# A change to a kernel

A Trainium2 kernel in raw Bass. Each change is traced through the code before it is run; then its result is given, and at the end why.

## The inputs

From the reference program:

~~~python
D_MODEL = 1024
BATCH = 1
SEQ = 1024
DEPTH = 1
CHUNK = 64
Q_BLOCK = 128
HEAD_DIM = 64
N_HEADS_A = 8
N_HEADS_B = 8
IDX_HEADS = 8
IDX_DIM = 64
TOPK_MAX = 256
ROPE_DIM = HEAD_DIM // 4
ROPE_THETA = 500000.0
N_GROUPS = 4
EXPERTS_PER_GROUP = 8
N_EXPERTS = N_GROUPS * EXPERTS_PER_GROUP
TOPK_IN_GROUP = 2
D_EXPERT = 512
EXPERT_BLOCK = 128
RMS_EPS = 1e-6
NEG_INF = -1e30
ATTN_SCALE = HEAD_DIM ** -0.5
IDX_SCALE = IDX_DIM ** -0.5
W_IN_SPLITS = (N_HEADS_A * HEAD_DIM, HEAD_DIM, HEAD_DIM, IDX_HEADS * IDX_DIM, IDX_DIM, IDX_HEADS,
               N_HEADS_B * HEAD_DIM, N_HEADS_B * HEAD_DIM, N_HEADS_B * HEAD_DIM, N_HEADS_B,
               D_MODEL, D_MODEL)
W_IN_COLS = sum(W_IN_SPLITS)
kernel_name = 'hybrid_dsa_fox_hiermoe_adaln_block'
_drawn_inputs = setup_inputs
def setup_inputs(seed: int = 0) -> dict:
    key = jax.random.key(seed)
    ks = jax.random.split(key, 24)
    L, D = DEPTH, D_MODEL
    def nrm(k, shape, scale):
        return jax.random.normal(k, shape, jnp.float32) * scale
    x = nrm(ks[0], (BATCH, SEQ, D), 1.0)
    c = nrm(ks[1], (BATCH, D), 1.0)
    start = jax.random.randint(ks[2], (BATCH, 1), 0, 64, dtype=jnp.int32) * CHUNK
    positions = (start + jnp.arange(SEQ, dtype=jnp.int32)[None, :]).astype(jnp.int32)
    return {
        'x': x,
        'c': c,
        'positions': positions,
        'w_mod': nrm(ks[3], (L, D, 6 * D), D ** -0.5),
        'b_mod': nrm(ks[4], (L, 6 * D), 0.02),
        'g_mix': 1.0 + nrm(ks[5], (L, D), 0.02),
        'w_in': nrm(ks[6], (L, D, W_IN_COLS), D ** -0.5),
        'b_forget': 2.0 + nrm(ks[7], (L, N_HEADS_B), 0.5),
        'w_out_a': nrm(ks[8], (L, N_HEADS_A * HEAD_DIM, D), (N_HEADS_A * HEAD_DIM) ** -0.5),
        'w_out_b': nrm(ks[9], (L, N_HEADS_B * HEAD_DIM, D), (N_HEADS_B * HEAD_DIM) ** -0.5),
        'w_out': nrm(ks[10], (L, D, D), D ** -0.5),
        'g_ffn': 1.0 + nrm(ks[11], (L, D), 0.02),
        'w_group': nrm(ks[12], (L, D, N_GROUPS), D ** -0.5),
        'b_group': nrm(ks[13], (L, N_GROUPS), 0.01),
        'w_router': nrm(ks[14], (L, D, N_EXPERTS), D ** -0.5),
        'b_router': nrm(ks[15], (L, N_EXPERTS), 0.01),
        'w_e_gate': nrm(ks[16], (L, N_EXPERTS, D, D_EXPERT), D ** -0.5),
        'w_e_up': nrm(ks[17], (L, N_EXPERTS, D, D_EXPERT), D ** -0.5),
        'w_e_down': nrm(ks[18], (L, N_EXPERTS, D_EXPERT, D), D_EXPERT ** -0.5),
        'g_final': 1.0 + nrm(ks[19], (D,), 0.02),
    }
def setup_inputs(seed=0):
    import zlib
    import numpy as np
    out = dict(_drawn_inputs(seed))
    spreads = {}
    factors = {'b_group': 6.754, 'b_router': 4.293, 'g_final': 2.839}
    for name, (base, spread) in spreads.items():
        noise = np.random.default_rng([zlib.crc32(name.encode()), seed]).standard_normal(out[name].shape)
        drawn = base * np.exp(spread * noise) if base else spread * noise
        out[name] = __import__('jax').numpy.asarray(drawn.astype(out[name].dtype))
    for name, factor in factors.items():
        out[name] = (out[name] * factor).astype(out[name].dtype)
    return out
~~~

## The kernel

This version passes the check below. Parts that the changes do not touch are left out, as marked.

~~~python
from contextlib import ExitStack
import numpy as np
import concourse.bass as bass
from concourse import mybir
F32 = mybir.dt.float32
F32R = mybir.dt.float32r
BF16 = mybir.dt.bfloat16
I32 = mybir.dt.int32
ALU = mybir.AluOpType
ACT = mybir.ActivationFunctionType
AX = mybir.AxisListType
ds = bass.ds
P = 128
D = 1024
S = 1024
KT = D // P
TT = S // P
HD = 64
# ... lines 19 to 24 left out
TOPK = 256
NG, EPG = 4, 8
# ... lines 27 to 33 stand in the diff
NX = DQ // P
NH_T = FQ // P
AHEAD = 2 * NT
SETS = 3
# ... lines 38 to 43 stand in the diff
C_QA, C_KA, C_VA, C_QI, C_KI, C_WI = 0, 512, 576, 640, 1152, 1216
C_QB, C_KB, C_VB, C_F, C_GA, C_GB = 1224, 1736, 2248, 2760, 2768, 3792
P_KI, P_WI, P_KA, P_VA, P_F, P_N = 0, 64, 72, 136, 200, 208
B0 = TOPK // P
NSB = TT - B0
# ... lines 49 to 53 left out
N_B, N_U = PAIRS * TT, 2 * PAIRS * TT
# ... lines 55 to 71 left out
        self.sem, self.n, self.i, self.per, self.n0 = sem, 0, None, 0, 0
    def up(self, ins, by=1):
        ins.then_inc(self.sem, by)
        self.n += by
        return self.now()
# ... lines 77 to 79 left out
        self.i, self.per, self.n0 = i, per, self.n
# ... lines 81 to 84 left out
def build(nc, x, c, positions, w_mod, b_mod, g_mix, w_in, b_forget, w_out_a, w_out_b, w_out, g_ffn,
          w_group, b_group, w_router, b_router, w_e_gate, w_e_up, w_e_down, g_final, out):
    w_in_v = w_in[0].rearrange("(t p) n -> p t n", p=P)
# ... lines 88 to 96 stand in the diff
            return ctx.enter_context(nc.sbuf_tensor(name, shape, dt))
        def sem(name):
            return ctx.enter_context(nc.semaphore(name))
# ... lines 100 to 103 left out
        with nc.sbuf_tensor("arena", [P, 51 * U], F32) as arena:
            pass
        rounded = [sb(f"rounded{u}", [P, U], F32R) for u in range(51)]
        def at(u, n, shape=None):
            a = arena[:, int(u * U):int(u * U) + n]
            if shape is not None:
                names = " ".join(f"a{k}" for k in range(len(shape)))
                a = a.rearrange(f"p ({names}) -> p {names}", **{f"a{k}": s for k, s in enumerate(shape)})
            return a
        ps = ctx.enter_context(nc.psum_tensor("ps", [P, 8, 512], F32))
        used = [0]
# ... lines 115 to 128 left out
        rstd = sm(TT)
# ... lines 130 to 139 left out
        acc = [at(49, U), at(50, U)] + [at(45 + j, U) for j in range(4)]
# ... lines 141 to 163 left out
        assert used[0] - late >= TT * (NG + NE)
        invf = sm(HALF)
        posi = sm(TT).bitcast(I32)
        cumT = at(36, U)
        sc = at(16, MTOT)
        bias = [[at(u, U) for u in s] for s in ((21, 22), (25, 29))]
        raw = [[at(u, U) for u in s] for s in ((23, 24), (27, 28))]
        vall = [at(u, U, [TT, P]) for u in (42, 12)]
        wB = [at(u, U, [KT, P]) for u in (11, 13, 41)]
        lg_b = [[at(u, U) for u in s] for s in ((30, 31), (32, 33), (34, 35), (36, 14))]
# ... lines 174 to 179 stand in the diff
        nmax = sm(16)
# ... lines 181 to 183 left out
        qaT = at(21, 4 * U, [4, S])
# ... lines 185 to 190 stand in the diff
        mT = at(16, 8 * U, [KT, S])
        wout = at(26, 8 * U, [KT, D])
# ... lines 193 to 196 left out
        x1 = at(0, 8 * U, [TT, D])
        ytmp = [at(42 + z, U) for z in range(2)]
        sqj = at(44, 512).bitcast(BF16)
        h2 = [at(49 + z, U) for z in range(2)]
        h2T = [at(24 + z, U, [KT, P]) for z in range(2)]
        wgr = at(44.5, KT * (NG + NE), [KT, NG + NE])
        bgr = ones[:, 0:NG + NE]
        lgt = small[:, late:late + TT * (NG + NE)].rearrange("p (t e) -> p t e", t=TT)
        doff = [26 * U]
        def dsp(n, shape=None):
            a = at(doff[0] / U, n, shape)
# ... lines 208 to 211 left out
        key4, oh4, ex4 = (dsp(TT * NG, [TT, NG]) for _ in range(3))
        ein, key8 = (dsp(TT * EPG, [TT, EPG]) for _ in range(2))
        oh8 = [dsp(TT * EPG, [TT, EPG]) for _ in range(2)]
        em = dsp(TT * NE, [TT, NE])
        ohe = [dsp(TT * NE, [TT, NE]) for _ in range(2)]
        mb = dsp(TT * NE // 2).bitcast(BF16).rearrange("q (t e) -> q t e", t=TT)
        mx = dsp((TT + 1) * NE // 2).bitcast(BF16).rearrange("q (t e) -> q t e", t=TT + 1)
        strict = dsp(P // 2).bitcast(BF16)
        oneb = dsp(P // 2).bitcast(BF16)
        nbi, nbf, pst, pend = (dsp(NE) for _ in range(4))
        i4, i8 = dsp(NG), dsp(EPG)
# ... lines 223 to 229 left out
        assert doff[0] <= 33.5 * U, doff[0] / U
        table = at(33.5, ROWS * 4, [ROWS, 4]).bitcast(I32)
        run_end, run_at, run_len = (upper[:, k * NE:(k + 1) * NE].bitcast(I32) for k in range(3))
        n_used = upper[:, 3 * NE:3 * NE + 1].bitcast(I32)
        w_gu = [at(u, 8 * U, [2, KT, FE]) for u in (8, 16, 0)]
        w_dn = [at(u, 4 * U, [FE // P, D]) for u in (34, 38, 28)]
        xg = [at(42 + q * DQ / U, DQ) for q in range(AHEAD)]
        xT = at(24, DQ, [NX, P])
        ye = [at(24.5 + z / 2, DQ) for z in range(2)]
        sg = [at(25.5 + z / 4, FQ) for z in range(2)]
        xrow = at(27, DQ)
        gu = at(26, FQ)
        hid = at(26.25, FQ)
        hidT = at(26.5, FQ, [NH_T, P])
# ... lines 244 to 249 stand in the diff
        mbc_ok = sem("mbc_ok")
# ... lines 251 to 261 left out
        x1_ok = sem("x1_ok")
# ... lines 263 to 270 left out
        r_in = sem("r_in")
        lg_ps = sem("lg_ps")
# ... lines 273 to 278 stand in the diff
        d_e = sem("d_e")
# ... lines 280 to 285 left out
        wgu_in = [sem(f"wgu_in{c}") for c in range(SETS)]
        wdn_in = [sem(f"wdn_in{c}") for c in range(SETS)]
# ... lines 288 to 290 left out
        xg_in = [sem(f"xg_in{q}") for q in range(AHEAD)]
# ... lines 292 to 298 left out
        ht_ps = sem("ht_ps")
        ht_ok = sem("ht_ok")
        down_ps = sem("down_ps")
        ye_ok = sem("ye_ok")
        y_out = [sem(f"y_out{z}") for z in range(2)]
        y_all = sem("y_all")
        f_sq = sem("f_sq")
        f_ms = sem("f_ms")
        f_rt = sem("f_rt")
        f_ok = sem("f_ok")
        out_ok = sem("out_ok")
        win_ok = sem("win_ok")
# ... lines 311 to 330 left out
        x_in = [sem(f"x_in{t}") for t in range(TT)]
# ... lines 332 to 377 left out
        def _(sp):
            sp.dma_start(cT, c.rearrange("o (t p) -> p (o t)", p=P), allow_slow_non_contiguous=True).then_inc(c_in, 16)
            sp.dma_start(bmod, b_mod[0, 0:2 * D].rearrange("(t p) -> p t", p=P), allow_slow_non_contiguous=True).then_inc(c_in, 16)
            sp.dma_start(gmix, g_mix[0].rearrange("(t p) -> p t", p=P), allow_slow_non_contiguous=True).then_inc(c_in, 16)
            sp.dma_start(posi, positions[0].rearrange("(t p) -> p t", p=P), allow_slow_non_contiguous=True).then_inc(c_in, 16)
            sp.dma_start(bfb, b_forget[0:1, :].to_broadcast([P, NH])).then_inc(c_in, 16)
            for n in range(2):
                sp.dma_start(wslot[n], w_mod_v[:, :, n * 512:(n + 1) * 512]).then_inc(mod_in[n], 16)
            for t in range(TT):
                sp.dma_start(xs[:, t, :], x_v[t]).then_inc(x_in[t], 16)
# ... lines 388 to 391 left out
            for a, b, n in ((C_KI, P_KI, 72), (C_KA, P_KA, 128), (C_F, P_F, NH)):
                sp.dma_start(wsmall[:, :, b:b + n], w_in_v[:, :, a:a + n], allow_slow_non_contiguous=True).then_inc(wi_in[0], 16)
# ... lines 394 to 405 left out
            for kt in range(0, KT, 2):
                sp.dma_start((at(8, 3 * U, [6, 512]) if kt < 6 else at(50, U, [2, 512]))[:, kt % 6:kt % 6 + 2, :],
# ... lines 408 to 411 left out
            def bias_rows(p):
                for z in range(2):
                    sp.dma_start(bias[p % 2][z], cum_d[2 * p + z:2 * p + z + 1, :].to_broadcast([P, S])).then_inc(row_in[p % 2], 16)
            def weights_b(p, j):
                col = (C_QB, C_KB, C_VB)[j] + p * P
                sp.dma_start(wB[j], w_in_v[:, :, col:col + P]).then_inc(wb_in[j], 16)
# ... lines 418 to 423 stand in the diff
                    weights_b(p + 1, j)
# ... lines 425 to 431 left out
            for q in range(4):
                sp.dma_start(bmb[:, q, :], b_mod[0:1, (2 + q) * D:(3 + q) * D].to_broadcast([P, D])).then_inc(bmb_in, 16)
            sp.dma_start(gffn, g_ffn[0:1, :].to_broadcast([P, D])).then_inc(bmb_in, 16)
            def weights_o(m, z):
                sp.dma_start(wO[z][0], w_in_v[:, :, ds(m * P + C_GA, P)]).then_inc(wo_in[z], 16)
# ... lines 437 to 443 stand in the diff
                for z in range(2):
# ... lines 445 to 447 left out
            for k in range(4):
# ... lines 449 to 451 left out
                    sp.wait_ge(g_ps, 2 * KT)
# ... lines 453 to 477 stand in the diff
            sp.dma_start(gfin, g_final.rearrange("(o n) -> o n", o=1).to_broadcast([P, D])).then_inc(gf_in, 16)
# ... lines 479 to 481 left out
            sp.wait_ge(x1_out, 16 * (TT + 1))
            sp.wait_ge(sq2_ok, TT)
            weights_gu(2, 2)
            sp.wait_ge(table_ok, 1)
# ... lines 486 to 504 stand in the diff
            sp.wait_ge(out_ok, 16 * TT)
        @block.gpsimd
        def _(pool):
            chain = Tally(pool_chain)
            def link(ins):
                pool.wait_ge(pool_chain, chain.up(ins))
            for j in range(HALF):
                pool.memset(invf[:, j:j + 1], float(np.float32(THETA) ** np.float32(-2 * j / ROPE))).then_inc(freq_ok, 1)
            for b in range(NSB):
                pool.memset(wm[:, b:b + 1], float(WB[B0 + b] - TOPK + 1)).then_inc(freq_ok, 1)
# ... lines 515 to 525 left out
            for t in range(TT):
# ... lines 527 to 533 left out
                chain.up(pool.tensor_copy(va[:, t, :], kraw[t % 2][:, P_VA:P_VA + HD]))
                chain.up(pool.tensor_scalar(wi[:, t, :], kraw[t % 2][:, P_WI:P_WI + NH], float(np.float32(NH ** -0.5)), None, ALU.mult))
# ... lines 536 to 541 stand in the diff
            for n in range(N_B):
# ... lines 543 to 552 left out
            pool.wait_ge(x1_ok, 2 * TT)
# ... lines 554 to 556 left out
            chain.up(pool.iota(i4, [[1, NG]], base=0, channel_multiplier=0, allow_small_or_imprecise_dtypes=True))
            chain.up(pool.iota(i8, [[1, EPG]], base=0, channel_multiplier=0, allow_small_or_imprecise_dtypes=True))
# ... lines 559 to 561 left out
            link(pool.iota(tokf, [[0, 2], [P * NT, TT]], base=0, channel_multiplier=NT, allow_small_or_imprecise_dtypes=True))
# ... lines 563 to 566 left out
            def gather(b, q):
                pool.tensor_copy(idx_g[q], table[:, ds(b, 1), 0]).then_inc(idxg_ok, 1)
                pool.wait_ge(idxg_ok, b + 1)
                pool.sem_inc(stand, 1)
                pool.indirect_dma_start(xg[q], None, h2_q, bass.IndirectOffsetOnAxis(idx_g[q], 0)).then_inc(xg_in[q], 16)
            def scatter_rows(b, q):
                pool.tensor_copy(idx_s[q], table[:, ds(b, 1), 1:3].rearrange("p o f -> p (o f)")).then_inc(idxs_ok, 1)
            pool.wait_ge(table_ok, 1)
            for q in range(AHEAD):
                gather(q, q)
            for q in range(2):
                scatter_rows(q, q)
# ... lines 579 to 584 stand in the diff
                    with pool.If(b < used):
                        pool.wait_ge(xg_ok, b + 1)
                        pool.sem_inc(stand, 1)
                        gather(b + AHEAD, q)
                        pool.wait_ge(y_out[z], 8 * AHEAD * i + 16 * (q // 2))
                        pool.sem_inc(stand, 1)
# ... lines 591 to 599 stand in the diff
            pool.sem_inc(y_all, 1)
        @block.scalar
        def _(act):
            act.wait_ge(c_in, 80)
            act.activation(sil, cT, ACT.Exp, scale=-1.0).then_inc(silu_e, 1)
            for t in range(TT):
                act.wait_ge(x_in[t], 16)
# ... lines 607 to 610 left out
            act.activation(rstd, ssq, ACT.Sqrt).then_inc(sqrt_ok, 1)
# ... lines 612 to 615 left out
            for n in range(0, 16, 2):
                act.wait_ge(xt_ps, n + 1)
                kt, half = n // 2, n % 2
                act.activation(hT[:, kt, half * 512:(half + 1) * 512], ps[:, n % 7, :], ACT.Identity,
# ... lines 620 to 652 left out
            def pj_evac(p, g):
                act.wait_ge(pj_ps, 6 * p + g + 1)
                j, half = g // 2, g % 2
# ... lines 656 to 685 left out
            def qa_turned(i):
                k, t = qa_turn_at(i), TILES[i]
                act.wait_ge(t_done, k + 1)
# ... lines 689 to 694 stand in the diff
                act.activation(h_hi[kt], hT[:, kt, :], ACT.Copy).then_inc(hhi_ok, 1)
# ... lines 696 to 722 left out
            def high_w(slot, n_in):
                act.wait_ge(wo_in[slot], n_in)
                for g in range(2):
                    act.activation(w_hi[slot][g], wO[slot][g].rearrange("q t n -> q (t n)"), ACT.Copy).then_inc(whi_ok, 1)
# ... lines 727 to 742 left out
            for t in range(TT + 1):
                if t < TT:
                    act.wait_ge(x1_ok, 2 * t + 2)
                    if t >= 1:
                        act.wait_ge(sq2_ok, t)
                    act.activation(sqj, x1[:, t, :], ACT.Square, accum_out=ssq[:, t:t + 1]).then_inc(sq2_ok, 1)
                    act.wait_ge(ms2_ok, t + 1)
                    act.activation(rstd[:, t:t + 1], ssq[:, t:t + 1], ACT.Sqrt).then_inc(sqrt2_ok, 1)
# ... lines 751 to 761 left out
            used = act.value_load(n_used[0:1, :], min_val=1, max_val=BLOCKS)
            def xt_copy(b):
                act.wait_ge(rows_ps, b + 1)
                act.activation(xT.rearrange("q a n -> q (a n)"), ps[:, 0, 0:DQ], ACT.Copy).then_inc(xt_c, 1)
            def gate_exp(b, z):
                act.wait_ge(gu_ps, b + 1)
                act.activation(sg[z], ps[:, 2, 0:FQ], ACT.Exp, scale=-1.0).then_inc(gexp_e, 1)
            def hid_turned(b):
                act.wait_ge(ht_ps, b + 1)
                act.activation(hidT.rearrange("q a n -> q (a n)"), ps[:, 4, 0:FQ], ACT.Copy).then_inc(ht_ok, 1)
            def row_copy(q, n):
                act.wait_ge(xg_in[q], n)
                act.activation(xrow, xg[q], ACT.Copy).then_inc(xg_ok, 1)
# ... lines 775 to 780 left out
            with act.Fori(0, BLOCKS // AHEAD) as i:
                for q in range(AHEAD):
                    b, z = AHEAD * i + q, q % 2
                    with act.If(b < used):
                        hid_turned(b)
                    with act.If(b + 1 < used):
                        act.wait_ge(hid_ok, b + 1)
                        gate_exp(b + 1, 1 - z)
                        xt_copy(b + 2)
# ... lines 790 to 796 stand in the diff
                act.wait_ge(f_ms, t + 1)
                act.activation(rstd[:, t:t + 1], ssq[:, t:t + 1], ACT.Sqrt).then_inc(f_rt, 1)
        @block.tensor
        def _(pe):
# ... lines 801 to 803 left out
            for n in range(16):
                kt, half = n // 2, n % 2
                if n >= 7:
                    pe.wait_ge(xt_act if (n - 7) % 2 == 0 else xt_dve, (n - 7) // 2 + 1)
                for j in range(4):
                    t = 4 * half + j
# ... lines 810 to 850 left out
            for n in range(0, N_IU, 2):
# ... lines 852 to 855 left out
                for a in range(0, w, 512):
                    e = min(a + 512, w)
                    for z in range(2):
                        half = slice(z * HD, (z + 1) * HD)
# ... lines 860 to 863 left out
            def pj_group(p, g):
                j, half = g // 2, g % 2
# ... lines 866 to 879 left out
            def scores(n):
# ... lines 881 to 890 left out
                for a in range(0, WB[b], 512):
                    e = min(a + 512, WB[b])
                    for z in range(2):
                        half = slice(z * HD, (z + 1) * HD)
# ... lines 895 to 950 left out
            def modulate(n):
# ... lines 952 to 954 left out
                else:
                    pe.wait_ge(mbc_ok, n)
                pe.matmul(ps[:, 7, :], ones[:], acc[2 + n // 2][:, (n % 2) * 512:(n % 2 + 1) * 512], start=True, stop=True).then_inc(mbc_ps, 1)
            for n in range(-2, N_U):
# ... lines 959 to 973 left out
                elif n >= N_U - TT:
# ... lines 975 to 981 stand in the diff
                    slot, half = z // 2, z % 2
                    w = wO[slot]
                    if half == 0:
                        pe.wait_ge(wo_in[slot], 64 * i + 64)
                    pe.wait_ge(mg_done, 4 * i + z + 1)
                    tok = slice(half * 512, (half + 1) * 512)
                    for g in range(2):
                        for kt in range(4):
                            m = pe.matmul(ps[:, 4 * half + 2 + g, :], w[2 + g][:, kt, :], oT[g][kt][:, tok], start=kt == 0, stop=kt == 3)
                    m.then_inc(yab_ps, 1)
                    if half == 0:
                        pe.wait_ge(wlo_ok, 4 * i + z + 2)
                    pe.wait_ge(hlo_ok, KT)
                    for g in range(2):
                        for kt in range(KT):
                            rows = slice(kt * P, (kt + 1) * P)
                            w_h, h_h = w_hi[slot][g][:, rows], h_hi[kt][:, tok]
# ... lines 999 to 1002 left out
            for t in range(TT + 2):
# ... lines 1004 to 1022 left out
                if t >= 2:
                    u = t - 2
                    if u == 0:
                        pe.wait_ge(r_in, 64)
# ... lines 1027 to 1029 left out
                    for kt in range(KT):
                        m = pe.matmul(ps[:, 6, 0:NG + NE], h2T[u % 2][:, kt, :], wgr[:, kt, :], start=kt == 0, stop=kt == KT - 1)
# ... lines 1032 to 1035 left out
            pe.matmul(ps[:, 0, 0:TT * NE], strict, mb.rearrange("q t e -> q (t e)"), start=True, stop=False)
            pe.matmul(ps[:, 0, 0:TT * NE], oneb, mxf[:, 0:TT * NE], start=False, stop=True)
            pe.matmul(ps[:, 1, 0:NE], oneb, mxf[:, TT * NE:], start=True, stop=True).then_inc(rank_ps, 1)
# ... lines 1039 to 1041 left out
                m = pe.matmul(ps[:, 2, 0:3 * ROWS], in_slot[:, j, :], in_block[:, j].rearrange("q f b -> q (f b)"), start=j == 0, stop=j == 2 * TT - 1)
            m.then_inc(table_ps, 1)
# ... lines 1044 to 1050 stand in the diff
            def gate_up(c, chunks):
# ... lines 1052 to 1058 stand in the diff
                pe.wait_ge(hid_ok, b + 1)
# ... lines 1060 to 1063 left out
            def down(b, c, loaded):
                pe.wait_ge(wdn_in[c], loaded)
                pe.wait_ge(ht_ok, b + 1)
                pe.wait_ge(ye_ok, b + 1)
                for k in range(FE // P):
                    for o in range(NT):
                        m = pe.matmul(ps[o * TB:(o + 1) * TB, 5, 0:DQ], hidT[:, k % NH_T, k // NH_T * TB:(k // NH_T + 1) * TB],
                                      w_dn[c][:, k, o * DQ:(o + 1) * DQ], start=k == 0, stop=k == FE // P - 1)
# ... lines 1072 to 1084 left out
            def expert(e, c, i, before):
                first = 0 if before is None else pe.value_load(run_at[0:1, ds(e, 1)], min_val=1, max_val=BLOCKS)
                blocks = pe.value_load(run_len[0:1, ds(e, 1)], min_val=1, max_val=RUN)
                pe.wait_ge(wgu_in[c], 32 * i + 32)
# ... lines 1089 to 1107 left out
            used = pe.value_load(n_used[0:1, :], min_val=1, max_val=BLOCKS)
# ... lines 1109 to 1111 left out
        def _(dve):
            chain = Tally(dve_chain)
            def link(ins):
                dve.wait_ge(dve_chain, chain.up(ins))
# ... lines 1116 to 1149 left out
            dve.tensor_scalar(ssq, ssq, 1.0 / D, EPS, ALU.mult, ALU.add).then_inc(ms_ok, 1)
            dve.wait_ge(sqrt_ok, 1)
            link(dve.reciprocal(rstd, rstd))
            for t in range(TT):
                dve.tensor_scalar(xs[:, t, :], xs[:, t, :], rstd[:, t:t + 1], None, ALU.mult).then_inc(xn_ok, 1)
# ... lines 1155 to 1166 left out
            for n in range(1, 16, 2):
                dve.wait_ge(xt_ps, n + 1)
                kt, half = n // 2, n % 2
# ... lines 1170 to 1294 left out
            def out_a(n):
# ... lines 1296 to 1302 stand in the diff
                    chain.up(dve.tensor_scalar(scb[b], scb[b], sigma[:, b:b + 1], None, ALU.mult))
# ... lines 1304 to 1307 left out
            def choose(b):
                w, thr = WB[B0 + b], thr_bits[:, b:b + 1]
# ... lines 1310 to 1314 left out
            def rope_a(i):
# ... lines 1316 to 1319 left out
                cs = cos2[:, t].rearrange("p a b -> p (a b)").unsqueeze(1)
                sn = sin2[:, t].rearrange("p a b -> p (a b)").unsqueeze(1)
                chain.up(dve.tensor_tensor(tq[:, 0], q, cs.to_broadcast([P, NH, ROPE]), ALU.mult))
                link(dve.tensor_tensor(tq[:, 1], q, sn.to_broadcast([P, NH, ROPE]), ALU.mult))
# ... lines 1324 to 1326 left out
            for n, b in CHOOSE_AT.items():
                parts.setdefault(n, []).append(lambda b=b: choose(b - B0))
            def modulate(n):
                if n == 0:
# ... lines 1331 to 1339 stand in the diff
                dve.tensor_tensor(h_lo[kt], hT[:, kt, :], h_hi[kt].bitcast(F32), ALU.subtract).then_inc(hlo_ok, 1)
            def low_w(slot, n):
                for g in range(2):
                    dve.wait_ge(whi_ok, n + g + 1)
                    dve.tensor_tensor(w_lo[slot][g], wO[slot][g].rearrange("q t n -> q (t n)"), w_hi[slot][g].bitcast(F32), ALU.subtract).then_inc(wlo_ok, 1)
# ... lines 1345 to 1349 left out
            for n in range(-2, N_U):
# ... lines 1351 to 1360 left out
                half = len(todo) // 2 if n + 2 < N_B else 0
# ... lines 1362 to 1394 left out
            dve.wait_ge(r_in, 64)
            def route_in(u):
                dve.wait_ge(lg_ps, u + 1)
                dve.tensor_tensor(lgt[:, u, :], ps[:, 6, 0:NG + NE], bgr, ALU.add).then_inc(lg_ok, 1)
            for t in range(TT):
                for n in range(2):
                    cols = slice(n * 512, (n + 1) * 512)
                    dve.wait_ge(y_ps, 2 * t + n + 1)
                    if t >= 2:
                        dve.wait_ge(x1_ok, 2 * (t - 2) + n + 1)
                    dve.tensor_tensor(ytmp[t % 2][:, cols], ps[:, 2 * (t % 2) + n, :], gt1[:, cols], ALU.mult).then_inc(yt_ok, 1)
                    if n == 0:
                        dve.wait_ge(x_in[t], 32)
                    dve.wait_ge(yt_ok, 2 * t + n + 1)
                    dve.tensor_tensor(x1[:, t, cols], x1[:, t, cols], ytmp[t % 2][:, cols], ALU.add).then_inc(x1_ok, 1)
                dve.wait_ge(sq2_ok, t + 1)
                dve.tensor_scalar(ssq[:, t:t + 1], ssq[:, t:t + 1], 1.0 / D, EPS, ALU.mult, ALU.add).then_inc(ms2_ok, 1)
                dve.wait_ge(sqrt2_ok, t + 1)
                link(dve.reciprocal(rstd[:, t:t + 1], rstd[:, t:t + 1]))
# ... lines 1414 to 1420 stand in the diff
            route_in(TT - 2)
# ... lines 1422 to 1424 left out
            grp, exl = lgt[:, :, 0:NG], lgt[:, :, NG:NG + NE]
            def first_of_max(vals, n, top, key, iota, onehot):
                link(dve.tensor_reduce(top, vals, AX.X, ALU.max))
                link(dve.tensor_tensor(key, vals, top.unsqueeze(2).to_broadcast([P, TT, n]), ALU.is_equal))
                link(dve.scalar_tensor_tensor(key, key, -2.0 * n, iota.unsqueeze(1).to_broadcast([P, TT, n]), ALU.mult, ALU.add))
                link(dve.tensor_reduce(kmin, key, AX.X, ALU.min))
# ... lines 1431 to 1446 stand in the diff
            link(dve.tensor_tensor(mb, ohe[0], ohe[1], ALU.add))
# ... lines 1448 to 1453 left out
            link(dve.tensor_reduce(pgr, ex4, AX.X, ALU.add))
# ... lines 1455 to 1460 left out
            link(dve.tensor_scalar(nbi.bitcast(I32), ps[:, 1, 0:NE], float(TB - 1), None, ALU.add))
            link(dve.tensor_scalar(nbi.bitcast(I32), nbi.bitcast(I32), TB.bit_length() - 1, None, ALU.logical_shift_right))
# ... lines 1463 to 1507 left out
            used = dve.value_load(n_used[0:1, :], min_val=1, max_val=BLOCKS)
            def silu(b, z):
                dve.wait_ge(gexp_e, b + 1)
                taken = chain.up(dve.tensor_copy(gu, ps[:, 2, 0:FQ]))
                plus = chain.up(dve.tensor_scalar(sg[z], sg[z], 1.0, None, ALU.add))
                dve.wait_ge(dve_chain, taken)
                dve.tensor_tensor(gu, gu, ps[:, 2, FQ:2 * FQ], ALU.mult).then_inc(gu_free, 1)
# ... lines 1515 to 1520 left out
            with dve.Fori(0, BLOCKS // AHEAD) as i:
                chain.enter(i, AHEAD * 3)
                for q in range(AHEAD):
                    b, z = AHEAD * i + q, q % 2
                    with dve.If(b + 1 < used):
                        dve.wait_ge(hid_ok, b + 1)
                        silu(b + 1, 1 - z)
                    with dve.If(b < used):
                        dve.wait_ge(down_ps, b + 1)
                        dve.wait_ge(idxs_ok, b + 1)
                        dve.wait_ge(y_out[z], 8 * AHEAD * i + 16 * (q // 2))
                        dve.scalar_tensor_tensor(ye[z], ps[:, 5, 0:DQ], idx_s[q][:, 1:2].bitcast(F32), gt2q,
                                                 ALU.mult, ALU.mult).then_inc(ye_ok, 1)
# ... lines 1534 to 1540 stand in the diff
                dve.reciprocal(rstd[:, t:t + 1], rstd[:, t:t + 1]).then_inc(yt_ok, 1)
                dve.wait_ge(yt_ok, 2 * TT + t + 1)
                dve.scalar_tensor_tensor(x1[:, t, :], x1[:, t, :], rstd[:, t:t + 1], gfin, ALU.mult, ALU.mult).then_inc(f_ok, 1)
_INS = ['x', 'c', 'positions', 'w_mod', 'b_mod', 'g_mix', 'w_in', 'b_forget', 'w_out_a', 'w_out_b', 'w_out', 'g_ffn',
        'w_group', 'b_group', 'w_router', 'b_router', 'w_e_gate', 'w_e_up', 'w_e_down', 'g_final']
_OUTS = [((1, S, D), 'float32')]
# ... lines 1547 to 1564 left out
~~~

## The check

Each version is built for the chip and then run in the instruction-level simulator with its race detector on. The run must end, and the outputs must be finite and agree with the reference within bounds. A version can fail by a data race, a semaphore race, a deadlock, NaN or inf, wrong values, a read of memory that it has not written, or a refusal by the build. The simulator fills memory that was never written with NaN and refuses most reads of bytes that still belong to an earlier tile. The race detector takes semaphore waits and drains, with what follows from them, as order. Queue order serves between TensorE's matmuls and transposes, except in the row-tile case below; on another engine it does not order a compute instruction's write after an earlier compute instruction's read, whatever the distance. It also counts as data races, when nothing orders them, two engines on one PSUM bank and 32-partition quadrant, reads included; two matmuls from different row tiles of one tiling mode into one bank and quadrant; and two Pool instructions in which different Q7 cores both read or both write the same 16 partitions, the cores being counted from each operand's start partition. A wait on an engine's compute instruction covers its earlier compute instructions. Most reads of SBUF or PSUM bytes last written under another tensor's name are refused, padding included.

## Change 1, to the kernel above

~~~diff
--- before.py
+++ after.py
@@ -27,7 +27,7 @@
 NE = NG * EPG
 FE = 512
 NSEL = 2
-NT = 2
+NT = 4
 TB = P // NT
 DQ = D // NT
 FQ = FE // NT
@@ -38,6 +38,7 @@
 BLOCKS = (S * NSEL // TB + NE + AHEAD - 1) // AHEAD * AHEAD
 RUN = S // TB
 ROWS = BLOCKS + AHEAD
+ORDER = [g * EPG + e for e in range(EPG) for g in range(NG)]
 EPS = 1e-6
 NEG = -1e30
 U = 1024
@@ -88,9 +89,9 @@
     w_mod_v = w_mod[0].rearrange("(t p) n -> p t n", p=P)
     x_v = x[0].rearrange("(t p) d -> t p d", p=P)
     h2_d = nc.dram_tensor("h2_rows", (S, D), F32).ap()
-    y_d = nc.dram_tensor("sum_rows", (S + P, D), F32).ap()
+    y_d = [nc.dram_tensor(f"sum_rows{z}", (S + P, D), F32).ap() for z in range(2)]
     h2_q = h2_d.rearrange("s (q d) -> (s q) d", q=NT)
-    y_q = y_d.rearrange("s (q d) -> (s q) d", q=NT)
+    y_q = [y.rearrange("s (q d) -> (s q) d", q=NT) for y in y_d]
     cum_d = nc.dram_tensor("cum_rows", (NH, S), F32).ap()
     with ExitStack() as ctx:
         def sb(name, shape, dt=F32):
@@ -174,6 +175,7 @@
         lg_a = [[at(u, U) for u in s] for s in ((30, 31), (34, 34.5), (32, 33), (35, 35.5))]
         pT_b = [at(43 + j / 2, 512) for j in range(4)]
         pT_a = [at(u, 512) for u in (36, 36.5, 14, 14.5)]
+        zeros = at(15, 512)
         oT = [[at(u, U) for u in (25, 27, 28, 29)], [at(37 + p, U) for p in range(PAIRS)]]
         junk = [at(49 + j / 2, 512).bitcast(BF16) for j in range(2)]
         eqt, pre, selt = at(11, U), at(13, U), at(42, U)
@@ -185,6 +187,7 @@
         bmb = at(8, 4 * U, [4, D])
         gffn = at(12, U)
         gt1, sh2, a2, gt2 = acc[2:6]
+        sh2_p = at(13, U)
         wO = [[at(8 + 3 * z, U, [KT, P]), at(9 + 3 * z, U, [KT, P]), at(10 + 3 * z, 512, [4, P]), at(10.5 + 3 * z, 512, [4, P])]
               for z in range(2)]
         eg = [at(34 + z, U) for z in range(2)]
@@ -244,6 +247,7 @@
         gt2q = at(44, DQ)
         idx_g = [ones[:, 40 + q:41 + q].bitcast(I32) for q in range(AHEAD)]
         idx_s = [ones[:, 48 + 2 * q:50 + 2 * q].bitcast(I32) for q in range(AHEAD)]
+        yb = at(8, 8 * U, [TT, D])
         gfin = acc[2]
         bmb_in = sem("bmb_in")
         mbc_ps = sem("mbc_ps")
@@ -273,6 +277,7 @@
         lg_ok = sem("lg_ok")
         dc_ok = sem("dc_ok")
         x1_out = sem("x1_out")
+        zero_out = sem("zero_out")
         g_sub = sem("g_sub")
         g_e = sem("g_e")
         d_sub = sem("d_sub")
@@ -418,6 +423,10 @@
             sp.wait_ge(rel_ps, N_IU)
             bias_rows(0)
             bias_rows(1)
+            sp.wait_ge(win_ok, 1)
+            for k in range(2):
+                sp.dma_start(y_d[1].rearrange("(t q) (k n) -> q t k n", q=P, k=2)[:, :, k, :],
+                             zeros.unsqueeze(1).to_broadcast([P, TT + 1, 512])).then_inc(zero_out, 16)
             for p in range(PAIRS - 1):
                 for j in range(2):
                     sp.wait_ge(pj_ps, 6 * p + 2 * j + 2)
@@ -437,7 +446,7 @@
                 sp.dma_start(wO[z][1], w_in_v[:, :, ds(m * P + C_GB, P)]).then_inc(wo_in[z], 16)
                 sp.dma_start(wO[z][2], w_out_a[0].rearrange("(t q) n -> q t n", q=P)[:, :, ds(m * P, P)]).then_inc(wo_in[z], 16)
                 sp.dma_start(wO[z][3], w_out_b[0].rearrange("(t q) n -> q t n", q=P)[:, :, ds(m * P, P)]).then_inc(wo_in[z], 16)
-            sp.wait_ge(mbc_ok, 9)
+            sp.wait_ge(mbc_ok, 10)
             for z in range(2):
                 weights_o(z, z)
             with sp.Fori(0, KT // 2 - 1) as i:
@@ -453,25 +462,25 @@
                 sp.dma_start(wout[:, 2 * k:2 * k + 2, :], w_out[0].rearrange("(t q) n -> q t n", q=P)[:, 2 * k:2 * k + 2, :]).then_inc(wout_in[k], 16)
             for t in range(TT):
                 sp.dma_start(x1[:, t, :], x_v[t]).then_inc(x_in[t], 16)
-            sp.dma_start(wgr[:, :, 0:NG], w_group[0].rearrange("(t q) n -> q t n", q=P), allow_slow_non_contiguous=True).then_inc(r_in, 16)
-            sp.dma_start(wgr[:, :, NG:NG + NE], w_router[0].rearrange("(t q) n -> q t n", q=P), allow_slow_non_contiguous=True).then_inc(r_in, 16)
+            sp.dma_start(wgr[:, :, 0:NG], w_group[0].rearrange("(q t) n -> q t n", q=P), allow_slow_non_contiguous=True).then_inc(r_in, 16)
+            sp.dma_start(wgr[:, :, NG:NG + NE], w_router[0].rearrange("(q t) n -> q t n", q=P), allow_slow_non_contiguous=True).then_inc(r_in, 16)
             sp.dma_start(bgr[:, 0:NG], b_group[0:1, :].to_broadcast([P, NG])).then_inc(r_in, 16)
             sp.dma_start(bgr[:, NG:NG + NE], b_router[0:1, :].to_broadcast([P, NE])).then_inc(r_in, 16)
             def weights_gu(c, e):
                 for j, w in enumerate((w_e_gate, w_e_up)):
-                    sp.dma_start(w_gu[c][:, j].rearrange("p (q t) n -> p q t n", q=NT),
-                                 w[0, ds(e, 1)].rearrange("o (q p t) n -> p (o q) t n", q=NT, p=P)).then_inc(wgu_in[c], 16)
+                    sp.dma_start(w_gu[c][:, j],
+                                 w[0, ORDER[e]].rearrange("(p t) n -> p t n", p=P)).then_inc(wgu_in[c], 16)
             def weights_dn(c, e):
-                sp.dma_start(w_dn[c].rearrange("p (q t) n -> p q t n", q=NT),
-                             w_e_down[0, ds(e, 1)].rearrange("o (q p t) n -> p (o q) t n", q=NT, p=P)).then_inc(wdn_in[c], 16)
+                sp.dma_start(w_dn[c].rearrange("p (q t) n -> p q t n", q=2),
+                             w_e_down[0, ORDER[e]].rearrange("(q p t) n -> p q t n", q=2, p=P)).then_inc(wdn_in[c], 16)
             weights_gu(0, 0)
             sp.wait_ge(mg_done, 2 * KT + 2)
             weights_dn(0, 0)
             for t in range(TT):
                 sp.wait_ge(x1_ok, 2 * t + 2)
-                sp.dma_start(y_d[t * P:(t + 1) * P, :], x1[:, t, :]).then_inc(x1_out, 16)
+                sp.dma_start(y_d[0][t * P:(t + 1) * P, :], x1[:, t, :]).then_inc(x1_out, 16)
                 if t == 0:
-                    sp.dma_start(y_d[S:S + P, :], x1[:, t, :]).then_inc(x1_out, 16)
+                    sp.dma_start(y_d[0][S:S + P, :], x1[:, t, :]).then_inc(x1_out, 16)
                 sp.wait_ge(h2_ok, t + 1)
                 sp.dma_start(h2_d[t * P:(t + 1) * P, :], h2[t % 2]).then_inc(h2_out[t % 2], 16)
             sp.wait_ge(x1_ok, 2 * TT)
@@ -486,19 +495,17 @@
             weights_dn(2, 2)
             sp.wait_ge(used_ok, 1)
             def next_expert(c, e):
-                free = sp.value_load(run_end[0:1, ds(e - SETS, 1)], min_val=1, max_val=BLOCKS)
+                free = sp.value_load(run_end[0:1, e - SETS:e - SETS + 1], min_val=1, max_val=BLOCKS)
                 sp.wait_ge(gu_ps, free)
                 weights_gu(c, e)
                 sp.wait_ge(down_ps, free)
                 weights_dn(c, e)
-            with sp.Fori(1, NE // SETS) as i:
-                for slot in range(SETS):
-                    next_expert(slot, SETS * i + slot)
-            for e in range(NE // SETS * SETS, NE):
+            for e in range(SETS, NE):
                 next_expert(e % SETS, e)
             sp.wait_ge(y_all, 1)
             for t in range(TT):
-                sp.dma_start(x1[:, t, :], y_d[t * P:(t + 1) * P, :]).then_inc(x_in[t], 16)
+                sp.dma_start(x1[:, t, :], y_d[0][t * P:(t + 1) * P, :]).then_inc(x_in[t], 16)
+                sp.dma_start(yb[:, t, :], y_d[1][t * P:(t + 1) * P, :]).then_inc(x_in[t], 16)
             for t in range(TT):
                 sp.wait_ge(f_ok, t + 1)
                 sp.dma_start(out[0].rearrange("(t q) d -> t q d", q=P)[t], x1[:, t, :]).then_inc(out_ok, 16)
@@ -536,6 +543,7 @@
                 pool.wait_ge(pool_chain, chain.now())
                 pool.tensor_tensor(fall[:, t, :], kraw[t % 2][:, P_F:P_F + NH], bfb, ALU.add).then_inc(k_spread, 1)
             pool.wait_ge(ip_ps, TT)
+            pool.memset(zeros, 0.0).then_inc(win_ok, 1)
             link(pool.memset(sc[:, 0:MOFF[B0]], 0.0))
             for b in range(B0):
                 pool.memset(sc[0:CHUNK, MOFF[b] + WB[b] - CHUNK:MOFF[b] + WB[b]], NEG).then_inc(win_ok, 1)
@@ -579,6 +587,7 @@
             pool.wait_ge(used_ok, 1)
             used = pool.value_load(n_used[0:1, :], min_val=1, max_val=BLOCKS)
             pool.wait_ge(x1_out, 16 * (TT + 1))
+            pool.wait_ge(zero_out, 32)
             with pool.Fori(0, BLOCKS // AHEAD) as i:
                 for q in range(AHEAD):
                     b, z = AHEAD * i + q, q % 2
@@ -591,9 +600,8 @@
                         scatter_rows(b + 2, (q + 2) % AHEAD)
                         pool.wait_ge(ye_ok, b + 2)
                         pool.wait_ge(idxs_ok, b + 1)
-                        pool.wait_ge(y_out[1 - z], 8 * AHEAD * i + 16 * ((q + 1) // 2))
                         pool.sem_inc(stand, 1)
-                        pool.indirect_dma_start(y_q, bass.IndirectOffsetOnAxis(idx_s[q][:, 0:1], 0), ye[z], None, compute_op=ALU.add).then_inc(y_out[z], 16)
+                        pool.indirect_dma_start(y_q[z], bass.IndirectOffsetOnAxis(idx_s[q][:, 0:1], 0), ye[z], None, compute_op=ALU.add).then_inc(y_out[z], 16)
                     pool.nop()
             for z in range(2):
                 pool.wait_ge(y_out[z], (used + (1 - z)) // 2 * 16)
@@ -689,6 +697,7 @@
                 act.activation(qaT[:, :, t * P:(t + 1) * P], ps[:, 4 + k % 2, :].rearrange("p (j m) -> p j m", j=4), ACT.Copy).then_inc(pt_copied, 1)
             def high(kt):
                 if kt == 0:
+                    act.wait_ge(zero_out, 32)
                     act.wait_ge(lg_done, 2 * (N_B + TT))
                 if kt == KT - 1:
                     act.wait_ge(pv_done, GROUP_AT[N_U])
@@ -790,7 +799,7 @@
                         row_copy((q + 3) % AHEAD, 16 * i + 16 * (1 + (q + 3) // AHEAD))
                     act.nop()
             for t in range(TT):
-                act.wait_ge(x_in[t], 48)
+                act.wait_ge(x1_ok, 2 * TT + t + 1)
                 if t >= 1:
                     act.wait_ge(f_sq, t)
                 act.activation(sqj, x1[:, t, :], ACT.Square, accum_out=ssq[:, t:t + 1]).then_inc(f_sq, 1)
@@ -975,7 +984,7 @@
                     modulate(n - (N_U - TT))
                 if groups:
                     values(n, groups - 1)
-            pe.wait_ge(mbc_ok, 9)
+            pe.wait_ge(mbc_ok, 10)
             pe.wait_ge(o_done, N_U)
             with pe.Fori(0, KT // 2) as i:
                 for z in range(4):
@@ -1044,7 +1053,7 @@
             pe.wait_ge(used_ok, 1)
             def rows_turned(b):
                 pe.wait_ge(xg_ok, b + 1)
-                rows_t = xrow.rearrange("r (p t) -> r t p", t=NX)
+                rows_t = xrow.rearrange("r (t p) -> r t p", t=NX)
                 for t in range(NX):
                     m = pe.transpose(ps[:, 0, t * P:(t + 1) * P], rows_t[:, t, :], ident[:])
                 m.then_inc(rows_ps, 1)
@@ -1052,7 +1061,7 @@
                 for k in chunks:
                     for o in range(NT):
                         m = pe.matmul(ps[o * TB:(o + 1) * TB, 2, 0:2 * FQ].rearrange("p (j n) -> p j n", j=2),
-                                      xT[:, k % NX, k // NX * TB:(k // NX + 1) * TB], w_gu[c][:, :, k, o * FQ:(o + 1) * FQ],
+                                      xT[:, k % NX, k // NX * TB:(k // NX + 1) * TB], w_gu[c].rearrange("p j k (q n t) -> p j k q t n", q=2, t=2)[:, :, k, o // 2, o % 2, :],
                                       start=k == 0, stop=k == KT - 1)
                 return m
             def hidden_turned(b):
@@ -1296,7 +1305,7 @@
                 _, p, b = UNITS[n]
                 dve.wait_ge(pv_done, GROUP_AT[n + 1])
                 dve.tensor_copy(oT[0][p][:, b * P:(b + 1) * P], ps[:, 6, 0:P]).then_inc(o_done, 1)
-            dve.wait_ge(win_ok, B0)
+            dve.wait_ge(win_ok, 1 + B0)
             def signs_back():
                 link(dve.tensor_tensor(thr_bits, thr_bits, sigma, ALU.mult))
                 for b in range(NSB):
@@ -1331,9 +1340,10 @@
                     dve.wait_ge(bmb_in, 80)
                 half = slice((n % 2) * 512, (n % 2 + 1) * 512)
                 dve.wait_ge(mbc_ps, n + 1)
-                dve.tensor_tensor(acc[2 + n // 2][:, half], ps[:, 7, :], bmb[:, n // 2, half], ALU.add).then_inc(mbc_ok, 1)
+                dve.tensor_tensor((sh2_p if n // 2 == 1 else acc[2 + n // 2])[:, half], ps[:, 7, :], bmb[:, n // 2, half], ALU.add).then_inc(mbc_ok, 1)
             def modulate_a2():
                 dve.wait_ge(mbc_ok, 8)
+                dve.tensor_copy(sh2.rearrange("q (k p) -> q p k", k=KT), sh2_p.rearrange("q (p k) -> q p k", k=KT)).then_inc(mbc_ok, 1)
                 dve.scalar_tensor_tensor(a2, a2, 1.0, gffn, ALU.add, ALU.mult).then_inc(mbc_ok, 1)
             def low(kt):
                 dve.wait_ge(hhi_ok, kt + 1)
@@ -1414,7 +1424,8 @@
                 if t >= 2:
                     dve.wait_ge(h2_out[t % 2], 16 * (t // 2))
                     dve.wait_ge(h2t_ps, t - 1)
-                link(dve.scalar_tensor_tensor(h2[t % 2], x1[:, t, :], rstd[:, t:t + 1], a2, ALU.mult, ALU.mult))
+                link(dve.scalar_tensor_tensor(h2[t % 2].rearrange("q (k p) -> q p k", k=KT), x1[:, t, :].rearrange("q (p k) -> q p k", k=KT),
+                                              rstd[:, t:t + 1], a2.rearrange("q (p k) -> q p k", k=KT), ALU.mult, ALU.mult))
                 dve.tensor_tensor(h2[t % 2], h2[t % 2], sh2, ALU.add).then_inc(h2_ok, 1)
                 if t >= 2:
                     route_in(t - 2)
@@ -1431,16 +1442,16 @@
                 link(dve.tensor_tensor(onehot, key, kmin.unsqueeze(2).to_broadcast([P, TT, n]), ALU.is_equal))
             first_of_max(grp, NG, gmx, key4, i4, oh4)
             dve.tensor_tensor(ex4, grp, gmx.unsqueeze(2).to_broadcast([P, TT, NG]), ALU.subtract).then_inc(g_sub, 1)
-            em4 = em.rearrange("q t (g e) -> q t g e", g=NG)
+            em4 = em.rearrange("q t (e g) -> q t g e", g=NG)
             link(dve.tensor_tensor(em4, exl.rearrange("q t (g e) -> q t g e", g=NG),
                                    oh4.unsqueeze(3).to_broadcast([P, TT, NG, EPG]), ALU.mult))
-            link(dve.tensor_reduce(ein, em.rearrange("q t (g e) -> q t e g", g=NG), AX.X, ALU.add))
+            link(dve.tensor_reduce(ein, em.rearrange("q t (e g) -> q t e g", g=NG), AX.X, ALU.add))
             first_of_max(ein, EPG, v1, key8, i8, oh8[0])
             link(dve.scalar_tensor_tensor(ein, oh8[0], NEG, ein, ALU.mult, ALU.add))
             first_of_max(ein, EPG, v2, key8, i8, oh8[1])
             dve.tensor_tensor(ee, v2, v1, ALU.subtract).then_inc(d_sub, 1)
             for k in range(2):
-                chain.up(dve.tensor_tensor(ohe[k].rearrange("q t (g e) -> q t g e", g=NG), oh4.unsqueeze(3).to_broadcast([P, TT, NG, EPG]),
+                chain.up(dve.tensor_tensor(ohe[k].rearrange("q t (e g) -> q t g e", g=NG), oh4.unsqueeze(3).to_broadcast([P, TT, NG, EPG]),
                                            oh8[k].unsqueeze(2).to_broadcast([P, TT, NG, EPG]), ALU.mult))
             dve.wait_ge(dve_chain, chain.now())
             chain.up(dve.memset(mx[:, 0, :], 0.0))
@@ -1534,7 +1545,13 @@
                     dve.nop()
                 chain.leave(BLOCKS // AHEAD)
             dve.wait_ge(gf_in, 16)
+            def both(t):
+                dve.wait_ge(x_in[t], 64)
+                dve.tensor_tensor(x1[:, t, :], x1[:, t, :], yb[:, t, :], ALU.add).then_inc(x1_ok, 1)
+            both(0)
             for t in range(TT):
+                if t + 1 < TT:
+                    both(t + 1)
                 dve.wait_ge(f_sq, t + 1)
                 dve.tensor_scalar(ssq[:, t:t + 1], ssq[:, t:t + 1], 1.0 / D, EPS, ALU.mult, ALU.add).then_inc(f_ms, 1)
                 dve.wait_ge(f_rt, t + 1)
~~~

### Trace

1. Hunks in diff order.
- `NT = 4`: TB 32, DQ 256, FQ 128, NX 2, NH_T 1, AHEAD 8, BLOCKS (64+32+7)//8*8 = 96, RUN 32, ROWS 104.
- `ORDER` renumbers the experts as e*4+g.
- `y_d`, `y_q`: two DRAM sums.
- New `zeros` at unit 15, `sh2_p` at 13, `yb` at 8..16, semaphore `zero_out`.
- SP: zero DMAs, `mbc_ok` 10, permuted router and expert weights, unrolled `next_expert`, `yb` loads.
- Pool: zero memset, wait on `zero_out`, removed `y_out[1 - z]` wait, scatter into `y_q[z]`.
- ACT: `zero_out` in `high(0)`, final wait on `x1_ok`.
- PE: `mbc_ok` 10, `xrow` view, strided gate/up operand.
- DVE: `win_ok` 1+B0, `sh2_p`, permuted h2, (e g) masks, `both(t)`.

2. Do the NT-sized buffers collide? `xg` takes 8*256 = 2048 columns from 42, ending at 44, where `gt2q` takes 256. `table` takes 104*4 = 416 columns from 33.5 and has 512 before `w_dn` at 34. `idx_g` fills columns 40..47 of `ones` and `idx_s` 48..63, adjacent without overlap. `xT` uses 24..24.25; `ye` starts at 24.5 and 25. All fit. The table product is 3*104 = 312 fp32 columns, inside one bank. The last gather asked for is row 95+8 = 103, below 104.

3. Does the `dsp` region stay under `assert doff[0] <= 33.5 * U`? The printed requests add up to about 1660 of 7680 columns. The sizes and places of `in_slot` and `in_block` are in left-out lines, and `in_block` has 16*3*ROWS elements, so it grows with ROWS. The total cannot be formed, and this stays an open risk.

4. Does the feature order still match? h2 is written through `"q (k p) -> q p k"` from x1 `"q (p k)"`, so stored column k*128+p is feature 8p+k. `sh2` is copied with the same permutation, while `a2` is read in natural order beside x1. A gathered quarter holds 256 stored columns. `xrow` split as `(t p)` puts chunk k = 2*quarter+t on partition p, again feature 8p+k. Weights `"(p t) n -> p t n"` put row 8p+k at [p, k]. The operands agree for k = 0, 3 and 7. The router weights became `(q t)`, which agrees if the left-out h2 transposes take contiguous 128-column chunks, as the old `(t q)` weights imply.

5. Does the hidden order match the down projection? Group o writes FE column (o//2)*256 + 2n + o%2. With NH_T = 1, `hidT[:, 0, k*32:(k+1)*32]` is group k at partition n. `w_dn` loads `"(q p t) n -> p q t n"`, so chunk k = 2q+t at p is row 256q+2p+t, the same number; k = 3, n = 5 gives 267 on both sides. The transpose view inside `hidden_turned` is left out, but a split by t = 1 has a single order.

6. Are four groups in bank 2 or 5 safe? They write partitions 0, 32, 64 and 96, one quadrant each, with all 128 rows. The Trainium skill's PSUM page says `first_mm` clears the bank only over the quadrants written, so one group's `start` leaves the others' sums alone. Each group writes 2*128 = 256 columns in bank 2 and DQ = 256 in bank 5. The moving operand's step of two fp32 elements is an ordinary free-dimension step.

7. Expert order. Masks use index e*4+g throughout: the `em4` write, the reduction over g, and `ohe`. Router columns remain (g e) in `exl`. `ORDER[4e+g] = 8g+e` picks the matching weights. For e = 3..31 the set e%3 equals the old loop slot, and two gate/up DMAs still give 32 per visit. The unroll makes 29 `value_load` calls on SP; whether registers suffice is not shown.

8. Does dropping the cross-parity wait expose accumulates? Even blocks now add into `y_q[0]` and odd ones into `y_q[1]`, separate tensors. Same-parity order rests on `pool.wait_ge(y_out[z], 8 * AHEAD * i + 16 * (q // 2))`: i=0,q=2 needs 16; i=0,q=7 needs 48; i=11,q=7 needs 752 after 47 earlier blocks of that parity. That meets the DMA page's demand for the earlier accumulate's semaphore. `idx_s[(q+2)%8]` was last used by block b-6, of the same parity, hence inside that count. The final waits cover both parities before `y_all`.

9. Are both sums initialised? `y_d[0]` receives x1 rows including S..S+P, guarded by `x1_out`. `y_d[1]` receives two DMAs of [128, 9, 512] covering every row and column half; Pool waits for `zero_out` 32 before any scatter.

10. Unit 15: `memset(zeros)` is the first `win_ok` increment, and `link` on the `sc` memset follows before the other two, so SP's wait for 1 means the zeros. DVE's bound moved to 3. Reuse is held back by `act.wait_ge(zero_out, 32)` ahead of all `h_hi` writes. Earlier occupants of unit 15 lie in left-out lines. ACT's new wait cannot make a cycle on the printed lines: the printed waits ahead of the SP zero DMAs are only for `rel_ps` and Pool's memset.

11. Unit 13: `sh2_p` shares bytes with `wB[1]`, `pre` and `wO[1][2:4]`. PE reads of `wB[1]` precede the modulation matmul that DVE waits for through `mbc_ps`. `weights_o(1, 1)` overwrites the unit only after `mbc_ok` 10, and the copy gives 9. The copy itself follows `mbc_ok` 8, so all halves are written and PE has finished reading `acc[3]`. The `pre` uses are DVE's own and their order is partly left out; an intervening `mbc_ps` wait separates the engines at least. The later add of `sh2` comes after `y_ps`, from a PE that waited for 10.

12. Final sum: `x_in[t]` reaches 16, 32, then 48 and 64 with both loads, and `both(t)` waits for the full 64, so neither completion can pass for the other. `yb` overlies weight set 0. Its last load was awaited by PE before the blocks whose `down_ps` leads to `ye_ok`, `y_out` and `y_all`. ACT waits `x1_ok` 16+t+1, counts 17 to 24, made in order by `both`. DVE scales x1 only after `f_rt`, which follows ACT's read and the add. `both(t+1)` needs no ACT result, so there is no cycle.

13. The printed chains close. Remaining risks are the build's space assertion, whose `in_slot` and `in_block` requests are in unseen lines, and SP registers; the tight slots for AHEAD = 8 in step 2 suit the new sizes exactly. The riskiest new access is the unserialised pair of accumulating scatters, closed by `y_q[z]` with the retained `y_out[z]` wait. A pass is forecast.

Verdict before the run: it passes the check (chance of passing: 71 in 100).

### Result

The version passed the check. It also gave the right result on a Trainium2 chip.

## Why change 1 passed

A near version failed with a data race:

~~~text
RaceCondition: Single-core race (core 0)
READ(sum_rows) without proper synchronization with prior op WRITE(sum_rows) that updates y_out0 to 16, but this READ only waited on y_out0 >= 0. Both are SDMA packets (numbered per (queue, engine) ring, over the whole run, in the order their producers registered them): prior is packet #9 on SWDGE queue 0 (qPoolDynamic) engine 7; current is packet #11 on SWDGE queue 0 (qPoolDynamic) engine 7: same ring (engine 7), but no packet from #9 up to (not including) #11 carries DMB, and a bit on the later packet itself orders nothing before it. Remedy: DMB on the earlier packet (or one between them) if  [cut]
[cut]
~~~

From that version to this one (the hunks that bear on the fault; 12 others are left out):

~~~diff
--- before.py
+++ after.py
@@ -34,6 +34,5 @@
 NX = DQ // P
 NH_T = FQ // P
-AHEAD = 8
-SUMS = 4
+AHEAD = 2 * NT
 SETS = 3
 BLOCKS = (S * NSEL // TB + NE + AHEAD - 1) // AHEAD * AHEAD
@@ -91,7 +90,7 @@
     x_v = x[0].rearrange("(t p) d -> t p d", p=P)
     h2_d = nc.dram_tensor("h2_rows", (S, D), F32).ap()
-    y_d = nc.dram_tensor("sum_rows", (S + P, D), F32).ap()
+    y_d = [nc.dram_tensor(f"sum_rows{z}", (S + P, D), F32).ap() for z in range(2)]
     h2_q = h2_d.rearrange("s (q d) -> (s q) d", q=NT)
-    y_q = y_d.rearrange("s (q d) -> (s q) d", q=NT)
+    y_q = [y.rearrange("s (q d) -> (s q) d", q=NT) for y in y_d]
     cum_d = nc.dram_tensor("cum_rows", (NH, S), F32).ap()
     with ExitStack() as ctx:
@@ -304,5 +306,5 @@
         down_ps = sem("down_ps")
         ye_ok = sem("ye_ok")
-        y_out = [sem(f"y_out{z}") for z in range(SUMS)]
+        y_out = [sem(f"y_out{z}") for z in range(2)]
         y_all = sem("y_all")
         f_sq = sem("f_sq")
@@ -580,22 +588,22 @@
             used = pool.value_load(n_used[0:1, :], min_val=1, max_val=BLOCKS)
             pool.wait_ge(x1_out, 16 * (TT + 1))
+            pool.wait_ge(zero_out, 32)
             with pool.Fori(0, BLOCKS // AHEAD) as i:
                 for q in range(AHEAD):
-                    b, z = AHEAD * i + q, q % SUMS
+                    b, z = AHEAD * i + q, q % 2
                     with pool.If(b < used):
                         pool.wait_ge(xg_ok, b + 1)
                         pool.sem_inc(stand, 1)
                         gather(b + AHEAD, q)
-                        pool.wait_ge(y_out[(q + 2) % SUMS], 4 * AHEAD * i + 16 * ((q + 2) // SUMS))
+                        pool.wait_ge(y_out[z], 8 * AHEAD * i + 16 * (q // 2))
                         pool.sem_inc(stand, 1)
                         scatter_rows(b + 2, (q + 2) % AHEAD)
                         pool.wait_ge(ye_ok, b + 2)
                         pool.wait_ge(idxs_ok, b + 1)
-                        pool.wait_ge(y_out[z], 4 * AHEAD * i + 16 * (q // SUMS))
                         pool.sem_inc(stand, 1)
-                        pool.indirect_dma_start(y_q, bass.IndirectOffsetOnAxis(idx_s[q][:, 0:1], 0), ye[z], None, compute_op=ALU.add).then_inc(y_out[z], 16)
+                        pool.indirect_dma_start(y_q[z], bass.IndirectOffsetOnAxis(idx_s[q][:, 0:1], 0), ye[z], None, compute_op=ALU.add).then_inc(y_out[z], 16)
                     pool.nop()
-            for z in range(SUMS):
-                pool.wait_ge(y_out[z], (used + (SUMS - 1 - z)) // SUMS * 16)
+            for z in range(2):
+                pool.wait_ge(y_out[z], (used + (1 - z)) // 2 * 16)
             pool.sem_inc(y_all, 1)
         @block.scalar
~~~

The likeliest break was removing the wait on `y_out[1 - z]` while consecutive accumulating scatters remain in flight. `y_q[z]` closes it: even and odd blocks add into different DRAM tensors. Within a tensor, `pool.wait_ge(y_out[z], 8 * AHEAD * i + 16 * (q // 2))` requires every earlier block of that parity: 16 at block 2, 48 at block 7.

The near version kept one `y_q` with four semaphores. Before scattering block b it waited for block b-2, through `y_out[(q + 2) % SUMS]`, and for block b-4, through `y_out[z]`; nothing covered b-1. At i=0, q=1 those waits are `y_out[3]` and `y_out[1]`, both at 0, while block 2 already waits for `y_out[0]` at 16. The message's prior WRITE raises `y_out0` to 16 and its READ waited only for 0, so the pair is likely blocks 0 and 1. Being on the same ring did not help, as the message says.

The rule stands in the Trainium skill's DMA page: an accumulate reads its destination and writes it later, so an earlier DMA on the same bytes must be awaited through its semaphore. The kernel before the change had one sum too, protected by `pool.wait_ge(y_out[1 - z], ...)`. Whether the near version loses additions on a chip is not run.

The trace in hindsight. The forecast was right. Step 8 decided it: the two parities go to separate tensors, and its counts recompute (16, 48, and 752 = 47 × 16). Step 13 named the same access as the riskiest, and the near version's race confirms that choice. 

Doubts left open that the pass settles: the `doff` assertion of step 3 (the printed 1660 recounts; `in_slot` and `in_block` are unseen) and SP registers for the 29 loads of step 7. Steps 4, 5, 10 and 11 rested partly on left-out lines: the h2 transposes, the inside of `hidden_turned`, unit 15's earlier users and the order around `pre`. The passing result agrees with those assumptions without showing the lines.

To carry over. When accumulating scatters into one DRAM tensor are allowed to overlap, check for each scatter that a wait covers every earlier scatter into that tensor, block b-1 included unless adjacent scatters go to different tensors; sharing a queue or ring is not enough.
